# A change to a kernel

A Trainium2 kernel in raw Bass. Each change is traced through the code before it is run; then its result is given, and at the end why.

## The inputs

From the reference program:

~~~python
D_MODEL = 1024
BATCH = 1
SEQ = 256
DEPTH = 2
CHUNK = 64
Q_BLOCK = 128
HEAD_DIM = 64
ATTN_HEADS = D_MODEL // 128
CONV_GROUPS = D_MODEL // 256
HGRN_HEADS = D_MODEL // 256
CONV_WIDTH = 3
ATTN_W = ATTN_HEADS * HEAD_DIM
CONV_C = CONV_GROUPS * HEAD_DIM
HGRN_W = HGRN_HEADS * HEAD_DIM
D_MIX = ATTN_W + CONV_C + HGRN_W
IN_SIZES = (ATTN_W, ATTN_W, ATTN_W, ATTN_HEADS,
            CONV_C, CONV_C, CONV_C,
            HGRN_W, HGRN_W, HGRN_W, HGRN_W)
D_IN = sum(IN_SIZES)
IN_SPLITS = [int(v) for v in np.cumsum(IN_SIZES)[:-1]]
D_FF = (7 * D_MODEL) // 2
N_EXPERTS = 8
TOP_K = 2
N_DENSE = (DEPTH + 1) // 2
N_MOE = DEPTH // 2
EPS = 1e-6
FORGET_BIAS_MEAN = 3.0
MASK_VALUE = -1e30
MASK_LOG_DECAY = -1e4
TINY = 1e-30
GRID_W = 64
A_HEADS = 8
A_KV_HEADS = 2
A_GROUP = A_HEADS // A_KV_HEADS
A_HEAD_DIM = 64
AXIAL_THETA = 10000.0
B_HEADS = 8
B_QK_DIM = 32
B_V_DIM = 2 * B_QK_DIM
B_ROT_DIM = B_QK_DIM // 4
ROPE_THETA = 500000.0
C_HEADS = 8
C_Q_RANK = 384
def setup_inputs(seed=0):
    out = dict(first_inputs(seed))
    for name, value in second_inputs(seed + 1).items():
        if name != "x":
            out[name + "_2"] = value
    return out
def setup_inputs(seed=0):
    import zlib
    import numpy as np
    out = dict(_drawn_inputs(seed))
    spreads = {}
    factors = {'hgrn_lb_logits': 6.948,
     'moe_router_b': 4.407,
     'ln1_g_2': 6.103,
     'a_q_norm_2': 8.0,
     'a_k_norm_2': 8.0,
     'b_lambda_2': 5.302,
     'b_subln_2': 8.0,
     'c_q_norm_2': 8.0,
     'c_kv_norm_2': 8.0,
     'ln2_g_2': 3.248,
     'final_g_2': 2.739}
    for name, (base, spread) in spreads.items():
        noise = np.random.default_rng([zlib.crc32(name.encode()), seed]).standard_normal(out[name].shape)
        drawn = base * np.exp(spread * noise) if base else spread * noise
        out[name] = __import__('jax').numpy.asarray(drawn.astype(out[name].dtype))
    for name, factor in factors.items():
        out[name] = (out[name] * factor).astype(out[name].dtype)
    return out
~~~

## The kernel

This version passes the check below. Parts that the changes do not touch are left out, as marked.

~~~python
import itertools
from contextlib import ExitStack
import numpy as np
import concourse.bass as bass
from concourse import mybir
F32 = mybir.dt.float32
F32R = mybir.dt.float32r
ACT = mybir.ActivationFunctionType
ALU = mybir.AluOpType
AX = mybir.AxisListType.X
P = 128
S = 256
NT = S // P
D = 1024
DK = D // P
DEPTH = 2
HD = 64
NH = 8
SLOT = [0, 2, 1, 3]
# ... lines 20 to 28 left out
LEVELS = 8
# ... lines 30 to 37 left out
QW = NOPE + ROT
# ... lines 39 to 60 left out
TABLES1 = ("tri", "cmask", "bsum", "lmask", "onehot", "lbw")
TABLES2 = ("cosA", "sinA", "rotA", "cosB", "sinB", "rotB", "cosC", "sinC", "rotC", "selC", "selCT")
# ... lines 63 to 68 left out
class Counts:
    def __init__(self):
        self.of = {}
    def next(self, sem, k=1):
        return self.of.setdefault(sem.name, Count()).next(k)
    def now(self, sem):
        return self.of.setdefault(sem.name, Count()).n
class Heads:
    def __init__(self, pair, value, place, dst, keys=S, bias=None, decay=None, less=None):
        self.pair, self.value, self.place, self.dst = pair, value, place, dst
        self.keys, self.bias, self.decay, self.less = keys, bias, decay, less
class Projection:
    def __init__(self, dst, tokens=False, scale=1.0, func=ACT.Copy, then=None, layer=None, wide=None):
        self.dst, self.tokens, self.scale, self.func = dst, tokens, scale, func
        self.then, self.layer, self.wide = then, layer, wide
def build(nc, io):
    ctx = ExitStack()
    with ctx:
        def sem(name):
            return ctx.enter_context(nc.semaphore(name))
        x_loaded, small_loaded, tables_loaded, stored = (
            sem(n) for n in ("x_loaded", "small_loaded", "tables_loaded", "out_stored"))
        raw_landed = [sem(f"raw_landed{i}") for i in range(RAW)]
        hi_ready, lo_ready, unit_used = sem("hi_ready"), sem("lo_ready"), sem("unit_used")
        consts_set, act_chain, dve_chain = sem("consts_set"), sem("act_chain"), sem("dve_chain")
# ... lines 94 to 102 stand in the diff
                             "hn_applied"))
        scored, biased, max_ready, exped, probs_ready, turned, pt_ready, mixed, mixed_out = (
            sem(n) for n in ("scored", "biased", "max_ready", "exped", "probs_ready", "turned", "pt_ready",
# ... lines 106 to 139 left out
        top = (nc.sbuf_base + 63) // 64 * 64
        def at(name, shape, offset, dtype=F32):
            return nc.alloc_sbuf_tensor_at(name, shape, dtype, offset=offset)
# ... lines 143 to 147 left out
        class Region:
            def __init__(self, start):
                self.top = start
            def put(self, name, shape, dtype=F32):
                t = at(name, shape, self.top, dtype)
                self.top += rows(shape)
                return t
        base = Region(top)
# ... lines 156 to 158 left out
        xT = base.put("xT", [P, DK, S])
        slow_raw = at("slow_raw", [P, UNIT], base.top)
        hT = base.put("hT", [P, DK, S])
        at_hhi = base.top
        hhi = base.put("hhi", [P, DK, S], F32R)
        at_hlo = base.top
        hlo = base.put("hlo", [P, DK, S], F32R)
# ... lines 166 to 176 stand in the diff
        selw = base.put("selw", [P, DK, 16])
        stat = base.put("stat", [P, PB, 8])
        overflow = base.put("overflow", [1, 1], mybir.dt.int32)
        arena = base.top
        PS = ctx.enter_context(nc.psum_tensor("PS", [P, 8, 512], F32))
        def banks(b, n):
            return PS[:, b:b + n, :].rearrange("p b c -> p (b c)")
        def pair(t, i):
            return t[:, 2 * i:2 * i + 2, :].rearrange("p t s -> p (t s)")
        def flat(t):
            return t[:].rearrange("p t s -> p (t s)")
        c1 = Region(arena)
        tri = c1.put("tri", [P, NT, S])
        iota = c1.put("iota", [P, P])
        at_moe = c1.top
# ... lines 192 to 197 stand in the diff
        yT = c1.put("yT", [P, DK, S])
        rgs = c1.put("rgs", [P, 2, S])
        rw = Region(c1.top)
        cx = rw.put("cx", [P, 2, S])
# ... lines 202 to 207 left out
        rd = Region(rw.top)
        rk = rd.put("rk", [P, 2, S])
        rkt = rd.put("rkt", [P, NT, S])
        lf = rd.put("lf", [P, NT, S])
        lf2 = rd.put("lf2", [P, NT, S])
        cy = rd.put("cy", [P, 2, S])
        ra = Region(rd.top)
        pb1 = [ra.put(f"pb1{i}", [P, 4, S]) for i in range(PB)]
# ... lines 216 to 222 stand in the diff
        rh = Region(rd.top)
        qe = [rh.put(f"qe{t}", [P, 2, LEVELS, P]) for t in range(NT)]
        ke = [rh.put(f"ke{t}", [P, 2, LEVELS, P]) for t in range(NT)]
        aT = rh.put("aT", [P, NT, 512])
        aX = hT[:, 2:4, :].rearrange("p t s -> p (t s)")
        am = hT[:, 0:2, :].rearrange("p t s -> p (t s)")
        ry = Region(rw.top)
# ... lines 230 to 249 left out
        r = Region(at_places)
        ohi = r.put("ohi", [P, D], F32R)
        olo = r.put("olo", [P, D], F32R)
        rows_hi_T = at("rows_hi_T", [P, NT, D], at_hhi, F32R)
        rows_lo_T = at("rows_lo_T", [P, NT, D], at_hlo, F32R)
        slots = small[:, 384:400]
# ... lines 256 to 262 stand in the diff
        soft = c2.top
        rp = Region(soft)
        pb2 = [rp.put(f"pb2{i}", [P, 4, S]) for i in range(PB)]
        pt2 = [rp.put(f"pt2{i}", [P, 4, NT, P]) for i in range(2)]
        r = Region(soft)
        chi = r.put("chi", [P, 5, S], F32R)
        clo = r.put("clo", [P, 5, S], F32R)
        r = Region(soft)
        y2hi = r.put("y2hi", [P, 12, S], F32R)
        y2lo = r.put("y2lo", [P, 12, S], F32R)
        r = Region(rp.top)
# ... lines 274 to 310 left out
        def fox_heads(l):
            jobs = []
            for t in range(NT):
                for c in range(2):
                    def head(i, c=c):
                        return 4 * c + SLOT[i]
                    def operands(i, t=t, head=head):
                        h = head(i)
                        lo = HD * (h % 2)
                        return (qkT[lo:lo + HD, h // 2, t * P:(t + 1) * P],
# ... lines 321 to 327 stand in the diff
                        dst=yT[:, 2 * c:2 * c + 2, t * P:(t + 1) * P]))
            return jobs
        def axial_heads():
            jobs = []
            for t in range(NT):
                for c in range(2):
                    def operands(i, t=t, c=c):
                        h, lo = 4 * (i // 2) + 2 * c + i % 2, HD * (i // 2)
                        return qa[lo:lo + HD, h % 4, t * P:(t + 1) * P], qa[lo:lo + HD, 4, :]
                    jobs.append(Heads(operands,
                                      value=lambda i, b: va[:, b, i // 2 * HD:(i // 2 + 1) * HD],
                                      place=lambda i: (HD * (i % 2), i // 2),
                                      dst=y2[:, c:4:2, t * P:(t + 1) * P]))
            return jobs
        def four_heads(t, c, operands, value, y_tiles, less=None):
            return Heads(lambda i: operands(4 * c + SLOT[i], t),
                         value=value and (lambda i, b: value(4 * c + SLOT[i], b)),
                         place=lambda i: (HD * (SLOT[i] % 2), SLOT[i] // 2),
                         dst=y2[:, y_tiles + 2 * c:y_tiles + 2 * c + 2, t * P:(t + 1) * P], less=less)
        def diff_heads():
            jobs = []
            for t in range(NT):
                for c in range(2):
                    for part in range(2):
                        def operands(h, t, part=part):
                            lo = HD * (h % 2) + 32 * part
# ... lines 354 to 371 left out
        def sync_program(sp):
            def load(s):
                if s >= RAW:
                    sp.wait_ge(lo_ready, s - RAW + 1)
                if U_FIRST <= s < U_SECOND:
                    src = io["wm"][MOE_ORDER[s - U_FIRST]]
                else:
                    src = io["ws"][s if s < U_FIRST else s - U_MOE]
                sp.dma_start(raw[s % RAW][:], src).then_inc(raw_landed[s % RAW], 16)
            sp.dma_start(xT[:], io["xT"]).then_inc(x_loaded, 16)
            sp.dma_start(v1[:], io["v1"]).then_inc(x_loaded, 16)
            load(0)
            load(1)
            for name, t in (("v2", v2), ("vx", vx), ("selT", selT), ("ident", ident), ("selw", selw), ("iota", iota)):
                sp.dma_start(t[:], io[name]).then_inc(small_loaded, 16)
            for name, t in zip(TABLES1, (tri, cmask, bsum, lmask, onehot, lbw)):
                sp.dma_start(t[:], io[name]).then_inc(small_loaded, 16)
            for s in range(2, U_SECOND + RAW):
                load(s)
            sp.wait_ge(expert_added, 4 * NE)
            flag = sp.value_load(overflow[0:1, 0:1], min_val=0, max_val=1)
            with sp.If(flag > 0):
                for r in range(1, ROUNDS):
                    with sp.Fori(0, NE) as e:
                        for i in range(PER_G * GE):
                            n = (r - 1) * U_MOE + i
                            sp.wait_ge(over_used, e * (PER_G * GE) + (n + 1))
                            sp.dma_start(slow_raw[:], io["wm"][bass.ds(e * (PER_G * GE) + i, 1), :, :].rearrange(
                                "a p n -> p (a n)")).then_inc(over_landed, 16)
                sp.wait_ge(over_added, 4 * NE * (ROUNDS - 1))
            for name in TABLES2:
                sp.dma_start(tables[name][:], io[name]).then_inc(tables_loaded, 16)
            for s in range(U_SECOND + RAW, U_ALL):
                load(s)
            for j in range(DK // 2):
                sp.wait_ge(h_scaled, 4 * 8 + j + 1)
                sp.dma_start(io["out"][:, 2 * j:2 * j + 2, :], hT[:, 2 * j:2 * j + 2, :]).then_inc(stored, 16)
            sp.wait_ge(stored, 16 * (DK // 2))
        def scalar_program(act):
# ... lines 411 to 413 left out
            def after(sem, k=1):
                act.wait_ge(sem, C.next(sem, k))
            def step(ins):
                ins.then_inc(act_chain, 1)
                act.wait_ge(act_chain, C.next(act_chain))
            def split_hi(s):
# ... lines 420 to 422 left out
                act.activation(whi[s % SPLIT][:], raw[s % RAW][:], ACT.Copy).then_inc(hi_ready, 1)
# ... lines 424 to 428 left out
            def norm(i, split=True):
                for j in range(DK // 2):
# ... lines 431 to 434 left out
                    act.activation(hT[:, 2 * j:2 * j + 2, :], xT[:, 2 * j:2 * j + 2, :], ACT.Square).then_inc(squared, 1)
                after(summed)
                act.activation(rstd, PS[:, SUMS, 0:S], ACT.Sqrt, bias=epsc[:], scale=1.0 / D).then_inc(rooted, 1)
                for j in range(DK // 2):
                    C.next(h_scaled)
                    if split:
                        act.wait_ge(h_scaled, C.now(h_scaled))
                        act.activation(hhi[:, 2 * j:2 * j + 2, :], hT[:, 2 * j:2 * j + 2, :], ACT.Copy).then_inc(h_hi, 1)
            def out_of(bank, dst, scale=1.0, func=ACT.Copy, wide=None):
                act.wait_ge(unit_used, take())
                src = PS[:, bank, :] if wide is None else PS[:, bank, :].rearrange("p (t c) -> p t c", t=wide)
                act.activation(dst, src, func, scale=scale).then_inc(drained, 1)
# ... lines 447 to 453 left out
            def head_norm(src, nt, rows_, scale, sq):
                act.activation(sq, src, ACT.Square).then_inc(hn_squared, 1)
                fill()
                after(hn_summed)
                act.activation(rs[0:rows_, :], PS[0:rows_, SUMS, 0:S], ACT.Sqrt, bias=epsc[0:rows_, :],
                               scale=scale).then_inc(hn_rooted, 1)
                fill()
            def attention(jobs, pbs, pts, fill_every=1):
# ... lines 462 to 464 left out
                for n in range(len(jobs) + 2):
                    if n < len(jobs):
                        j, pb, b, w = jobs[n], pbs[n % PB], 2 * (n % 2), jobs[n].keys
                        sp = PS[:, b:b + 2, :].rearrange("p b (h k) -> p b h k", h=2)
                        m, z = stat[:, n % PB, 0:4], stat[:, n % PB, 4:8]
                        if n >= PB:
                            act.wait_ge(turned, turned_before + turns[n - PB + (jobs[n - PB].value is None)])
# ... lines 472 to 477 left out
                    if n >= 2 and jobs[n - 2].value:
                        after(mixed)
                        act.activation(jobs[n - 2].dst, PS[:, 6, 0:2 * P].rearrange("p (t q) -> p t q", t=2),
                                       ACT.Copy).then_inc(mixed_out, 1)
# ... lines 482 to 484 left out
                    if 1 <= n <= len(jobs) and jobs[n - 1].value:
# ... lines 486 to 490 left out
                        act.activation(pts[k % 2][:, :, 0:kb, :], tp[:, :, 0:kb, :], ACT.Copy).then_inc(pt_ready, 1)
                        k += 1
            def decays():
                act.wait_ge(drained, C.now(drained))
                act.activation(flat(lf), flat(zf), ACT.Sigmoid).then_inc(z_sigmoid, 1)
                act.activation(flat(rkt), flat(zf), ACT.Sigmoid, scale=-1.0).then_inc(z_sigmoid, 1)
# ... lines 497 to 499 left out
            def first_mixer(l):
# ... lines 501 to 505 left out
                if l == 0:
                    after(lb_shifted)
                    act.activation(lbw[:], lbw[:], ACT.Exp).then_inc(lb_exped, 1)
                z, a, e = (ft[:, i, :].rearrange("p (t h) -> p t h", t=NT) for i in range(3))
                after(flogit_taken)
                step(act.activation(a, z, ACT.Abs))
                step(act.activation(e, a, ACT.Exp, scale=-1.0))
                act.activation(a, e, ACT.Ln, bias=1.0).then_inc(softplus_done, 1)
# ... lines 514 to 520 stand in the diff
                attention(fox_heads(l), pb1, pt1)
                fill(len(fillers))
                after(rk_turned)
                act.activation(flat(rk), PS[:, 6, :], ACT.Copy).then_inc(rk_ready, 1)
# ... lines 525 to 528 left out
                act.activation(aX.rearrange("p (b s) -> p b s", b=2), PS[:, 0:2, 0:2 * P], ACT.Copy).then_inc(cross_taken, 1)
                after(hgrn_done)
                act.activation(pair(yT, 3), PS[:, 5, :], ACT.Copy).then_inc(hgrn_taken, 1)
                after(hgrn_taken)
                act.wait_ge(mixed_out, C.now(mixed_out))
                after(conv_ready)
                head_norm(yT[:], DK, 16, 1.0 / HD, hT[:])
                for j in range(DK // 2):
# ... lines 537 to 539 left out
                    act.activation(yhi[:, 2 * j:2 * j + 2, :], yT[:, 2 * j:2 * j + 2, :], ACT.Copy).then_inc(y_hi, 1)
                for j in range(DK // 2):
                    take()
            def swiglu():
                def up(g):
# ... lines 545 to 549 left out
                    act.activation(ahi[i][:], sil[i][:].rearrange("p (t s) -> p t s", t=2), ACT.Copy).then_inc(ff_hi, 1)
# ... lines 551 to 555 left out
            def routed(r):
                for i in range(16):
                    es, k, b = slice(4 * (i // DK), 4 * (i // DK) + 4), i % DK, i % 4 * 2
                    after(gathered)
                    act.activation(xghi[:, es, k, :], PS[:, b, :].rearrange("p (e s) -> p e s", e=4),
                                   ACT.Copy).then_inc(taken_act, 1)
                after(places_turned)
                act.activation(pm[:].rearrange("p e s -> p (e s)"), banks(0, 4), ACT.Copy).then_inc(places_taken, 1)
# ... lines 564 to 606 left out
            def second_mixer(l):
# ... lines 608 to 641 left out
                for i in range(2):
                    act.wait_ge(unit_used, take())
                    act.activation(qc[0:QW, 4 * i:4 * i + 4, :],
                                   banks(4 + 2 * i, 2).rearrange("p (h s) -> p h s", s=S)[0:QW, :, :], ACT.Copy,
                                   scale=QW ** -0.5).then_inc(drained, 1)
# ... lines 647 to 710 left out
        def vector_program(dve):
# ... lines 712 to 714 left out
            def after(sem, k=1):
                dve.wait_ge(sem, C.next(sem, k))
            def step(ins):
                ins.then_inc(dve_chain, 1)
                dve.wait_ge(dve_chain, C.next(dve_chain))
            def split_lo(s):
                dve.wait_ge(hi_ready, s + 1)
                dve.tensor_tensor(wlo[s % SPLIT][:], raw[s % RAW][:], whi[s % SPLIT][:].bitcast(F32),
                                  ALU.subtract).then_inc(lo_ready, 1)
# ... lines 724 to 728 left out
            def norm(i, split=True):
# ... lines 730 to 732 left out
                for j in range(DK // 2 + 1):
# ... lines 734 to 738 left out
                    if j and split:
                        ts = slice(2 * j - 2, 2 * j)
                        after(h_hi)
                        dve.tensor_tensor(hlo[:, ts, :], hT[:, ts, :], hhi[:, ts, :].bitcast(F32),
                                          ALU.subtract).then_inc(h_ready, 1)
# ... lines 744 to 752 left out
                    if f.then == "conv":
                        short_conv(f.layer)
# ... lines 755 to 761 stand in the diff
                    after(hn_spread)
                    for t in range(t0, min(t0 + 2, nt)):
                        ins = dve.scalar_tensor_tensor(
                            out=dst[:, t, :], in0=dst[:, t, :], scalar=gain(t),
                            in1=PS[:, b, (t - t0) * S:(t - t0 + 1) * S], op0=ALU.mult, op1=ALU.mult)
                    ins.then_inc(hn_applied, 1)
                    C.next(hn_applied)
            def rope(buf, nt, n, which, tmp):
# ... lines 770 to 775 left out
                dve.tensor_tensor(tmp, out[0:n, 0:nt, :], wide(sin), ALU.mult).then_inc(rope_taken, 1)
# ... lines 777 to 780 left out
            def attention(jobs, pbs, fill_every=1):
# ... lines 782 to 784 left out
                for n in range(len(jobs) + 2):
                    if n < len(jobs):
                        j, pb, b, w = jobs[n], pbs[n % PB], 2 * (n % 2), jobs[n].keys
                        sp = PS[:, b:b + 2, :].rearrange("p b (h k) -> p b h k", h=2)
                        m, z = stat[:, n % PB, 0:4], stat[:, n % PB, 4:8]
                        after(scored)
                        if j.bias:
                            if n >= PB:
                                dve.wait_ge(turned, turned_before + turns[n - PB])
                            for i in range(4):
                                col, mask = j.bias(i)
# ... lines 796 to 805 left out
                    if n < len(jobs):
# ... lines 807 to 817 left out
                        if j.value is None:
                            dve.wait_ge(probs_ready, C.now(probs_ready))
            def lower_bounds():
# ... lines 821 to 824 left out
                dve.tensor_tensor(b, b, m, ALU.subtract).then_inc(lb_shifted, 1)
# ... lines 826 to 834 left out
            def short_conv(l):
                w = vec1(l, "conv").rearrange("p (t j) -> p t j", t=2)
                dve.wait_ge(drained, C.now(drained))
# ... lines 838 to 844 left out
                dve.tensor_tensor(pair(yT, 2), flat(cb), flat(cy), ALU.mult).then_inc(conv_ready, 1)
# ... lines 846 to 857 left out
            def first_mixer(l):
# ... lines 859 to 865 left out
                fb = vec1(l, "fbias").unsqueeze(1).to_broadcast([P, NT, NH])
                after(flogit_done)
                dve.tensor_tensor(z, PS[:, 6, 0:NT * NH].rearrange("p (t h) -> p t h", t=NT), fb,
                                  ALU.add).then_inc(flogit_taken, 1)
# ... lines 870 to 877 stand in the diff
                for t in range(NT):
                    if t == 0:
                        decayed(0)
                    for v in range(LEVELS):
                        b = v % 4 * 2
                        after(level_done)
                        mask = lmask[:, v, :].unsqueeze(1).unsqueeze(1).to_broadcast([P, 2, 2, P])
                        dst = aT[:, t, :] if v == 0 else am
                        dve.tensor_tensor(dst.rearrange("p (b g s) -> p b g s", b=2, g=2),
                                          PS[:, b:b + 2, 0:2 * P].rearrange("p b (g s) -> p b g s", g=2), mask,
                                          ALU.mult).then_inc(level_masked, 1)
# ... lines 889 to 896 left out
                dve.wait_ge(hn_applied, C.now(hn_applied))
                dve.tensor_tensor(pair(yT, 3), pair(yT, 3), flat(rgs), ALU.mult).then_inc(y_gated, 1)
                for j in range(DK // 2):
                    ts = slice(2 * j, 2 * j + 2)
                    after(y_hi)
                    dve.tensor_tensor(ylo[:, ts, :], yT[:, ts, :], yhi[:, ts, :].bitcast(F32),
                                      ALU.subtract).then_inc(y_split, 1)
# ... lines 904 to 918 left out
            def swiglu():
                def up(g):
# ... lines 921 to 925 left out
                    dve.tensor_tensor(sil[i][:], sil[i][:], PS[:, 5 + 2 * i, :], ALU.mult).then_inc(act_mult, 1)
                    after(ff_hi)
                    dve.tensor_tensor(alo[i][:], sil[i][:].rearrange("p (t s) -> p t s", t=2),
                                      ahi[i][:].bitcast(F32), ALU.subtract).then_inc(ff_ready, 1)
# ... lines 930 to 1060 left out
            def second_mixer(l):
# ... lines 1062 to 1086 left out
                dve.tensor_tensor(clo[:], cc[:, 0:5, :], chi[:].bitcast(F32), ALU.subtract).then_inc(latent_ready, 1)
# ... lines 1088 to 1094 left out
                for n in range(3):
                    after(y_hi)
                    dve.tensor_tensor(y2lo[:, 4 * n:4 * n + 4, :], y2[:, 4 * n:4 * n + 4, :],
                                      y2hi[:, 4 * n:4 * n + 4, :].bitcast(F32), ALU.subtract).then_inc(y_split, 1)
                for jj in range(2):
                    for n in range(3):
# ... lines 1101 to 1103 left out
                        for i in range(2):
                            dst = pair(mg, 2 * jj + i)
                            dve.tensor_tensor(dst if n == 0 else gs[i][:], pair(sg, 4 * n + 2 * jj + i),
                                              PS[:, b + i, :], ALU.mult).then_inc(gated, 1)
# ... lines 1108 to 1115 left out
                    for i in range(2):
                        after(merged_hi)
                        ts = slice(4 * jj + 2 * i, 4 * jj + 2 * i + 2)
                        dve.tensor_tensor(mlo[:, ts, :], mg[:, ts, :], mhi[:, ts, :].bitcast(F32),
                                          ALU.subtract).then_inc(merged_ready, 1)
                project_to_x()
            def relu_ffn():
                def up(g):
# ... lines 1124 to 1126 left out
                    dve.tensor_tensor(rl[i][:], rl[i][:], rl[i][:], ALU.mult).then_inc(relu_squared, 1)
                    after(ff_hi)
                    dve.tensor_tensor(blo[i][:], rl[i][:].rearrange("p (t s) -> p t s", t=2),
                                      bhi[i][:].bitcast(F32), ALU.subtract).then_inc(ff_ready, 1)
# ... lines 1131 to 1137 left out
            dve.memset(ones[:], 1.0).then_inc(consts_set, 1)
            dve.memset(epsc[:], EPS).then_inc(consts_set, 1)
            after(x_loaded, 32)
            split_lo(0)
            split_lo(1)
            norm(0)
            after(small_loaded, 16 * 12)
            first_mixer(0)
            norm(1)
            swiglu()
            norm(2)
            first_mixer(1)
            norm(3, split=False)
# ... lines 1151 to 1156 left out
                for r in range(1, ROUNDS):
                    over_round(r)
            for l in range(DEPTH):
                norm(4 + 2 * l)
                if l == 0:
                    after(tables_loaded, 16 * len(TABLES2))
                second_mixer(l)
                norm(5 + 2 * l)
                relu_ffn()
            norm(8, split=False)
        def tensor_program(pe):
            C = Counts()
# ... lines 1169 to 1172 left out
            def after(sem, k=1):
                pe.wait_ge(sem, C.next(sem, k))
            def empty(b, n, sem):
                emptied[b:b + n] = [(sem, C.next(sem))] * n
            def claim(b, n=1):
                for sem, value in dict.fromkeys(x for x in emptied[b:b + n] if x):
                    pe.wait_ge(sem, value)
                emptied[b:b + n] = [None] * n
            def mm(out, a, b, start, stop):
                return pe.matmul(out, a, b, start=start, stop=stop, skip_group_check=True)
# ... lines 1183 to 1235 left out
            def head_norm(nt, sel_of, selT_of, rows_, sq, banks4):
                fill()
                claim(SUMS)
                after(hn_squared)
                for t in range(nt):
                    ins = mm(PS[0:rows_, SUMS, 0:S], sel_of(t), sq[:, t, :], t == 0, t == nt - 1)
                ins.then_inc(hn_summed, 1)
                empty(SUMS, 1, hn_rooted)
                fill()
                after(hn_inverse)
                for t0 in range(0, nt, 2):
# ... lines 1247 to 1253 stand in the diff
                out = banks(0, (nt + 1) // 2).rearrange("p (t s) -> p t s", s=S)
                for t in range(nt):
                    ins = mm(out[0:n, t, :], tables["rot" + which][0:n, 0:n], buf[:, t, :], True, True)
# ... lines 1257 to 1259 left out
            def attention(jobs, pbs, pts, fill_every=1):
                before = C.now(probs_ready)
                C.next(probs_ready, len(jobs))
                turns = weighs = 0
                for n in range(len(jobs) + 2):
                    if n < len(jobs):
# ... lines 1266 to 1276 stand in the diff
                            C.next(exped)
                        else:
                            empty(b, 2, exped)
                    if n >= 2 and jobs[n - 2].value:
                        j, pt = jobs[n - 2], pts[weighs % 2]
# ... lines 1282 to 1292 stand in the diff
                        fill()
                    if 1 <= n <= len(jobs) and jobs[n - 1].value:
                        j = jobs[n - 1]
                        buf = pbs[(n - 1 - (j.less is not None)) % PB]
# ... lines 1297 to 1305 left out
            def first_mixer(l):
# ... lines 1307 to 1310 left out
                    unit_tok(4 + i, hhi, hlo)
                    empty(4 + i, 1, drained)
                fillers.extend(waiting_projections1(l))
                if l == 0:
                    after(small_loaded, 16 * 12)
                wf = vec1(l, "wf").rearrange("p (k h) -> p k h", k=DK)
                claim(6)
                pe.wait_ge(h_scaled, C.now(h_scaled))
                for t in range(NT):
                    for k in range(DK):
                        ins = mm(PS[:, 6, t * NH:(t + 1) * NH], hT[:, k, t * P:(t + 1) * P], wf[:, k, :],
                                 k == 0, k == DK - 1)
                ins.then_inc(flogit_done, 1)
                empty(6, 1, flogit_taken)
                claim(6)
                claim(7)
                after(lsf_ready)
                for t in range(NT):
                    for b in range(t + 1):
                        mm(PS[:, 6, t * NH:(t + 1) * NH], tri[:, b, t * P:(t + 1) * P], lsf[:, b, :], b == 0, b == t)
# ... lines 1331 to 1341 stand in the diff
                claim(6)
                after(decays_ready)
                kp = PS[:, 6, :].rearrange("p (g s) -> p g s", g=2)
                for g in range(2):
                    for t in range(NT):
                        ins = pe.transpose(kp[:, g, t * P:(t + 1) * P], rkt[:, t, g * P:(g + 1) * P], ident[:])
# ... lines 1348 to 1357 left out
                for t in range(NT):
                    after(decayed_ready)
                    for v in range(LEVELS):
                        b = v % 4 * 2
                        claim(b, 2)
                        for h in range(4):
                            lo, g = HD * (h % 2), h // 2
# ... lines 1365 to 1371 left out
                for h in range(4):
                    lo, g = HD * (h % 2), h // 2
# ... lines 1374 to 1379 left out
                pe.wait_ge(cross_taken, C.now(cross_taken))
                for h in range(4):
                    lo = HD * (h % 2)
                    for t in range(NT):
                        out = PS[lo:lo + HD, 5, (h // 2) * S + t * P:(h // 2) * S + (t + 1) * P]
                        hs = slice((h % 2 * 2 + h // 2) * P, (h % 2 * 2 + h // 2 + 1) * P)
                        vs = slice(h * HD, (h + 1) * HD)
                        if t:
                            mm(out, ri[:, 0, vs], aX[:, hs], True, False)
# ... lines 1389 to 1395 stand in the diff
                for j in range(DK // 2):
                    unit_T(j, hi, lo)
# ... lines 1398 to 1428 left out
            def router():
# ... lines 1430 to 1432 left out
                pe.wait_ge(h_scaled, C.now(h_scaled))
# ... lines 1434 to 1494 left out
            def experts():
# ... lines 1496 to 1532 left out
                for n in range(1, NG):
                    up(n)
                    if n % GE == 1 and n > 1:
                        pe.wait_ge(out_lo, C.now(out_lo))
# ... lines 1537 to 1544 left out
                pe.wait_ge(out_lo, C.now(out_lo))
# ... lines 1546 to 1575 left out
                    pe.wait_ge(over_added, e * 4 + ((r - 1) * NE * 4 + 4))
            def second_mixer(l):
                for i in range(3):
# ... lines 1579 to 1585 stand in the diff
                pe.wait_ge(hn_applied, qa_done)
                rope(qa[:, 0:5, :], 5, P, "A")
                after(rope_done)
                claim(4)
                for t in range(NT):
                    ins = pe.transpose(PS[:, 4, t * P:(t + 1) * P], qa[:, 5, t * P:(t + 1) * P], ident[:])
                ins.then_inc(va_turned, 1)
                empty(4, 1, va_ready)
                pe.wait_ge(va_ready, C.now(va_ready))
                attention(axial_heads(), pb2, pt2)
                fill(max(0, len(fillers) - 15))
                qkb_done = C.now(drained)
                fill()
                claim(0, 4)
                pe.wait_ge(drained, qkb_done)
# ... lines 1601 to 1609 stand in the diff
                C.next(rope_done)
                fill(len(fillers))
                after(latent_ready)
# ... lines 1613 to 1680 left out
                    over_round(r)
            emptied[0:8] = [None] * 8
            for l in range(DEPTH):
                norm(4 + 2 * l)
                if l == 0:
                    after(tables_loaded, 16 * len(TABLES2))
                second_mixer(l)
                norm(5 + 2 * l)
                relu_ffn()
            norm(8, split=False)
        with nc.Block() as block:
            block.sync(sync_program)
# ... lines 1693 to 1695 left out
def constants():
# ... lines 1697 to 1702 left out
    bsum = np.zeros((P, NT, LEVELS, P), f)
    lmask = np.zeros((P, LEVELS, P), f)
# ... lines 1705 to 1727 left out
    row, col = angles(pos // 64, 32, 10000.0), angles(pos % 64, 32, 10000.0)
# ... lines 1729 to 1731 left out
    for which, (n, sp) in spans.items():
# ... lines 1733 to 1742 left out
    selw = np.zeros((P, DK, 16), f)
# ... lines 1744 to 1760 left out
def pack(inp):
# ... lines 1762 to 1798 left out
    two = lambda v: np.concatenate([v, v])[:, None]
# ... lines 1800 to 1807 left out
    v2 = []
# ... lines 1809 to 1821 left out
def kernel(**inputs):
# ... lines 1823 to 1826 left out
    io = {k: nc.dram_tensor(f"in_{k}", a.shape, F32, kind="ExternalInput").ap() for k, a in arrays.items()}
    io["out"] = nc.dram_tensor("out_T", (P, DK, S), F32, kind="ExternalOutput").ap()
# ... lines 1829 to 1832 left out
~~~

## The check

Each version is built for the chip and then run in the instruction-level simulator with its race detector on. The run must end, and the outputs must be finite and agree with the reference within bounds. A version can fail by a data race, a semaphore race, a deadlock, NaN or inf, wrong values, a read of memory that it has not written, or a refusal by the build. The simulator fills memory that was never written with NaN and refuses most reads of bytes that still belong to an earlier tile.

## Change 1, to the kernel above

~~~diff
--- before.py
+++ after.py
@@ -94,9 +94,9 @@
         squared, summed, rooted = sem("squared"), sem("summed"), sem("rooted")
         h_scaled, h_hi, h_ready, x_added = sem("h_scaled"), sem("h_hi"), sem("h_ready"), sem("x_added")
         drained = sem("projection_drained")
-        flogit_done, flogit_taken, softplus_done, lsf_ready, dcum_done, decay_taken = (
+        flogit_done, flogit_taken, softplus_done, lsf_ready, dcum_done, decay_taken, decay_rest = (
             sem(n) for n in ("flogit_done", "flogit_taken", "softplus_done", "lsf_ready", "dcum_done",
-                             "decay_taken"))
+                             "decay_taken", "decay_rest"))
         lb_shifted, lb_exped = sem("lb_shifted"), sem("lb_exped")
         hn_squared, hn_summed, hn_rooted, hn_inverse, hn_spread, hn_applied = (
             sem(n) for n in ("hn_squared", "hn_summed", "hn_rooted", "hn_inverse", "hn_spread",
@@ -166,11 +166,14 @@
         v1 = base.put("v1", [P, DEPTH, V1N])
         v2 = base.put("v2", [P, DEPTH, V2N])
         vx = base.put("vx", [P, 8 + 64 + 8 + 64])
+        selT_r = at("selT_r", [16, DK, P], base.top, F32R)
         selT = base.put("selT", [16, DK, P])
         ident = base.put("ident", [P, P])
         ones = base.put("ones", [P, P])
         epsc = base.put("epsc", [P, 1])
         rs = base.put("rs", [16, S])
+        rs_hi = at("rs_hi", [16, S], base.top, F32R)
+        rs_lo = at("rs_lo", [16, S], base.top + 4 * S, F32R)
         small = base.put("small", [P, 512])
         rstd = small[:, 0:S]
         qs1 = base.put("qs1", [P, 1])
@@ -192,6 +195,7 @@
         cmask = c1.put("cmask", [P, NT, S])
         bsum = c1.put("bsum", [P, NT, LEVELS * P])
         lmask = c1.put("lmask", [P, LEVELS, P])
+        onehot_r = at("onehot_r", [NH, NH, P], c1.top, F32R)
         onehot = c1.put("onehot", [NH, NH, P])
         lbw = c1.put("lbw", [P, DEPTH, S])
         lbl = c1.put("lbl", [P, DEPTH, S])
@@ -216,7 +220,8 @@
         pt1 = [ra.put(f"pt1{i}", [P, 4, NT, P]) for i in range(2)]
         qkT = ra.put("qkT", [P, 8, S])
         vtok = ra.put("vtok", [P, NT, 512])
-        nd = ra.put("nd", [NH, S])
+        nd_hi = ra.put("nd_hi", [NH, S], F32R)
+        nd_lo = ra.put("nd_lo", [NH, S], F32R)
         lsf = ra.put("lsf", [P, NT, NH])
         dq = ra.put("dq", [P, NT, NH])
         ft = ra.put("ft", [P, 3, NT * NH])
@@ -256,7 +261,9 @@
         gates = small[:, 32:48]
         gsl = small[:, 400:408]
         c2 = Region(arena)
-        tables = {n: c2.put(n, io[n].shape) for n in TABLES2}
+        tables = {n: c2.put(n, io[n].shape) for n in TABLES2[:-1]}
+        selCT_r = at("selCT_r", io["selCT"].shape, c2.top, F32R)
+        tables["selCT"] = c2.put("selCT", io["selCT"].shape)
         nlam = c2.put("nlam", [P, 4])
         y2 = c2.put("y2", [P, 12, S])
         sg = c2.put("sg", [P, 24, S])
@@ -321,7 +328,7 @@
                                 qkT[lo:lo + HD, 4 + h // 2, 0:(t + 1) * P])
                     jobs.append(Heads(
                         operands, keys=(t + 1) * P,
-                        decay=lambda i, t=t, head=head: (onehot[:, head(i), :], nd[:, 0:(t + 1) * P]),
+                        decay=lambda i, nd, t=t, head=head: (onehot_r[:, head(i), :], nd[:, 0:(t + 1) * P]),
                         bias=lambda i, t=t, head=head: (dq[:, t, head(i):head(i) + 1], cmask[:, t, 0:(t + 1) * P]),
                         value=lambda i, b, head=head: vtok[:, b, head(i) * HD:(head(i) + 1) * HD],
                         place=lambda i: (HD * (SLOT[i] % 2), SLOT[i] // 2),
@@ -514,7 +521,7 @@
                 after(dcum_done)
                 act.activation(dq[:], PS[:, 6, 0:NT * NH].rearrange("p (t h) -> p t h", t=NT),
                                ACT.Copy).then_inc(decay_taken, 1)
-                act.activation(nd[:], PS[0:NH, 7, 0:S], ACT.Copy, scale=-1.0).then_inc(decay_taken, 1)
+                act.activation(nd_hi[:], PS[0:NH, 7, 0:S], ACT.Copy, scale=-1.0).then_inc(decay_taken, 1)
                 act.wait_ge(drained, C.now(drained))
                 head_norm(qkT[:], 8, 16, 1.0 / HD, hT[:])
                 C.next(hn_applied, 4)
@@ -755,7 +762,10 @@
             def head_norm(dst, nt, rows_, gain, banks4):
                 fill()
                 after(hn_rooted)
-                dve.reciprocal(rs[0:rows_, :], rs[0:rows_, :]).then_inc(hn_inverse, 1)
+                step(dve.reciprocal(rs[0:rows_, :], rs[0:rows_, :]))
+                step(dve.tensor_copy(rs_hi[0:rows_, :], rs[0:rows_, :]))
+                dve.tensor_tensor(rs_lo[0:rows_, :], rs[0:rows_, :], rs_hi[0:rows_, :].bitcast(F32),
+                                  ALU.subtract).then_inc(hn_inverse, 1)
                 fill()
                 for t0 in range(0, nt, 2):
                     b = banks4[(t0 // 2) % len(banks4)]
@@ -870,8 +880,10 @@
                 after(softplus_done)
                 dve.scalar_tensor_tensor(out=lsf[:], in0=z, scalar=0.0, in1=a, op0=ALU.min,
                                          op1=ALU.subtract).then_inc(lsf_ready, 1)
+                after(decay_taken, 2)
+                dve.scalar_tensor_tensor(out=nd_lo[:], in0=PS[0:NH, 7, 0:S], scalar=-1.0, in1=nd_hi[:].bitcast(F32),
+                                         op0=ALU.mult, op1=ALU.subtract).then_inc(decay_rest, 1)
                 head_norm(qkT, 8, 16, lambda t: qs1[:] if t < 4 else vec1(l, "kg"), [4, 5])
-                after(decay_taken, 2)
                 attention(fox_heads(l), pb1)
                 fill(len(fillers))
                 after(rk_ready)
@@ -1247,7 +1259,9 @@
                     b = banks4[(t0 // 2) % len(banks4)]
                     claim(b)
                     for t in range(t0, min(t0 + 2, nt)):
-                        ins = mm(PS[:, b, (t - t0) * S:(t - t0 + 1) * S], selT_of(t), rs[0:rows_, :], True, True)
+                        out = PS[:, b, (t - t0) * S:(t - t0 + 1) * S]
+                        mm(out, selT_of(t), rs_hi[0:rows_, :], True, False)
+                        ins = mm(out, selT_of(t), rs_lo[0:rows_, :], False, True)
                     ins.then_inc(hn_spread, 1)
                     empty(b, 1, hn_applied)
             def rope(buf, nt, n, which):
@@ -1266,11 +1280,13 @@
                         j, b, w = jobs[n], 2 * (n % 2), jobs[n].keys
                         sp = PS[:, b:b + 2, :].rearrange("p b (h k) -> p b h k", h=2)
                         claim(b, 2)
-                        for i in range(4):
-                            out = sp[:, i // 2, i % 2, 0:w]
-                            ins = mm(out, *j.pair(i), True, j.decay is None)
-                            if j.decay:
-                                ins = mm(out, *j.decay(i), False, True)
+                        for i in (0, 2, 1, 3):
+                            ins = mm(sp[:, i // 2, i % 2, 0:w], *j.pair(i), i % 2 == 0, j.decay is None)
+                        if j.decay:
+                            for i in range(4):
+                                out = sp[:, i // 2, i % 2, 0:w]
+                                mm(out, *j.decay(i, nd_hi), False, False)
+                                ins = mm(out, *j.decay(i, nd_lo), False, True)
                         ins.then_inc(scored, 1)
                         if j.bias:
                             empty(b, 2, biased)
@@ -1282,11 +1298,14 @@
                         weighs += 1
                         claim(6)
                         after(pt_ready)
-                        for i in range(4):
-                            lo, col = j.place(i)
+                        low, high = (sorted((i for i in range(4) if j.place(i)[0] == lo), key=lambda i: j.place(i)[1])
+                                     for lo in (0, HD))
+                        for two in zip(low, high):
                             for b in range(j.keys // P):
-                                ins = mm(PS[lo:lo + HD, 6, col * P:(col + 1) * P], j.value(i, b), pt[:, i, b, :],
-                                         b == 0, b == j.keys // P - 1)
+                                for i in two:
+                                    lo, col = j.place(i)
+                                    ins = mm(PS[lo:lo + HD, 6, col * P:(col + 1) * P], j.value(i, b), pt[:, i, b, :],
+                                             b == 0, b == j.keys // P - 1)
                         ins.then_inc(mixed, 1)
                         empty(6, 1, mixed_out)
                     if n % fill_every == 0:
@@ -1331,11 +1350,11 @@
                 for b in range(NT):
                     ins = mm(PS[0:NH, 7, 0:S], lsf[:, b, :], tri[:, b, :], b == 0, b == NT - 1)
                 ins.then_inc(dcum_done, 1)
+                empty(6, 1, decay_taken)
                 C.next(decay_taken)
-                empty(6, 2, decay_taken)
-                decay_taken_now = C.now(decay_taken)
-                head_norm(8, lambda t: selw[:, t, :], lambda t: selT[:, t, :], 16, hT, [4, 5])
-                pe.wait_ge(decay_taken, decay_taken_now)
+                empty(7, 1, decay_rest)
+                head_norm(8, lambda t: selw[:, t, :], lambda t: selT_r[:, t, :], 16, hT, [4, 5])
+                pe.wait_ge(decay_rest, C.now(decay_rest))
                 pe.wait_ge(hn_applied, C.now(hn_applied))
                 attention(fox_heads(l), pb1, pt1)
                 fill(len(fillers))
@@ -1389,7 +1408,7 @@
                         ins = mm(out, ri[:, t, vs], aT[:, t, hs], t == 0, True)
                 ins.then_inc(hgrn_done, 1)
                 empty(5, 1, hgrn_taken)
-                head_norm(DK, lambda t: selw[:, t, :], lambda t: selT[:, t, :], 16, hT, [4, 5])
+                head_norm(DK, lambda t: selw[:, t, :], lambda t: selT_r[:, t, :], 16, hT, [4, 5])
                 split_in_pairs(y_split)
                 project_to_x(yhi, ylo)
             def project_to_x(hi, lo):
@@ -1579,7 +1598,7 @@
                     unit_T(4 + i % 2, hhi, hlo)
                     empty(4 + i % 2, 1, drained)
                 fillers.extend(waiting_projections2())
-                head_norm(5, lambda t: selw[:, t, :], lambda t: selT[:, t, :], 16, hT, [4, 5])
+                head_norm(5, lambda t: selw[:, t, :], lambda t: selT_r[:, t, :], 16, hT, [4, 5])
                 qa_done = C.now(hn_applied)
                 fill()
                 claim(0, 3)
@@ -1601,9 +1620,9 @@
                 rope(qkb[:], 8, P, "B")
                 after(rope_done)
                 attention(diff_heads(), pb2, pt2, fill_every=2)
-                head_norm(4, lambda t: selw[:, t, :], lambda t: selT[:, t, :], 16, hT, [4, 5])
+                head_norm(4, lambda t: selw[:, t, :], lambda t: selT_r[:, t, :], 16, hT, [4, 5])
                 fill(max(0, len(fillers) - 12))
-                head_norm(5, lambda t: tables["selC"][:, t, :], lambda t: tables["selCT"][:, t, :], 16, hT, [4, 5])
+                head_norm(5, lambda t: tables["selC"][:, t, :], lambda t: selCT_r[:, t, :], 16, hT, [4, 5])
                 fill()
                 claim(0, 1)
                 rope(cc[0:QW, 5:6, :], 1, QW, "C")
~~~

### Trace

1. The hunks, in order.
   - Semaphores: `decay_rest` is added.
   - Base region: `selT_r` (F32R over `selT`); `rs_hi` and `rs_lo` placed at `base.top`.
   - c1: `onehot_r` over `onehot`.
   - ra: `nd` becomes `nd_hi` and `nd_lo`.
   - c2: `selCT` is allocated last, with `selCT_r` over it.
   - `fox_heads`: `decay` takes `nd` as an argument.
   - Act: the second `decay_taken` write goes to `nd_hi`.
   - DVE `head_norm`: reciprocal, copy, subtract.
   - DVE `first_mixer`: the `decay_taken` wait moves earlier, and `nd_lo` is computed from bank 7.
   - PE `head_norm`: two matmuls per t.
   - PE `attention`: score order and start flags; mix order in bank 6.
   - PE `first_mixer`: bookkeeping for banks 6 and 7.
   - The call sites use `selT_r` and `selCT_r`.

2. Which bytes do `rs_hi` and `rs_lo` cover? They are placed after `rs = base.put("rs", [16, S])`, so `base.top` is where `small` is put next. `rs_hi` is `small[0:16, 0:256]`, which is `rstd`. `rs_lo` starts 4*256 = 1024 bytes later and is `small[0:16, 256:512]`, which includes `slots` (384:400) and `gsl` (400:408). `small` is 512*4 = 2048 bytes per partition, so both fit.

3. Is `rstd` alive when DVE writes `rs_hi`? `rstd` is written by Act's Sqrt in `norm` and consumed in making `hT`, which `h_scaled` announces. Act copies `hhi` only after `h_scaled`, and DVE waits `h_hi` before `hlo`, so the scaling has ended before the split norm returns. `head_norm` runs only in the two mixers, after such norms. In the other direction, the next `norm` writes `rstd` after(summed), a PE increment issued behind the spread matmuls. The Trainium skill states that matmuls start and complete in program order, so those reads are over. `gates`, `slots` and `gsl` belong to the expert phase, which lies after `first_mixer(1)` and before `second_mixer(0)`; no printed `head_norm` call falls in between. No printed line keeps `small` alive across a `head_norm`.

4. DVE chain in `head_norm`. `step(dve.reciprocal(...))` waits for its own `dve_chain` count, then `step(dve.tensor_copy(rs_hi...))` waits again, then the subtract increments `hn_inverse` once. The Trainium skill warns that a same-engine read after write is not safe without a semaphore; both steps supply one. `hn_inverse` still rises by 1 per call, matching `after(hn_inverse)`. Can a second `head_norm` overwrite `rs_hi` while PE still reads it? DVE waits `hn_rooted`, Act waits `hn_summed`, and PE raises that behind the previous spread matmuls. Closed by that chain.

5. PE spread. For each t, `mm(out, selT_of(t), rs_hi, True, False)` is followed by the `rs_lo` one with start False. Two t share a bank (256 columns each): t=1's start clears the bits of the whole bank, but t=0's hi and lo are both done by then, and data are not cleared. Operands are [16,128] and [16,256], both F32R, output 256 fp32 columns. The selector and one-hot values pass through the F32R view; the DMA writes the bytes under `selT`, `onehot` and `tables["selCT"]`, and PE waits `small_loaded` 16*12 and `tables_loaded` before reading. The aliases start at the same `top` as the put that follows them. `TABLES2[:-1]` drops exactly `selCT`, the last name, so the layout does not move. Whether the builder objects to an F32R operand whose bytes were written under an F32 name is not decided by any printed line.

6. `nd_hi` and `nd_lo`. Act writes `nd_hi = -PS[0:8,7]` and raises `decay_taken` to 2 (`dq` made it 1). DVE waits 2 and computes `PS*(-1) - nd_hi`, which is the remainder with the right sign. It has one PSUM input, which the Trainium skill allows, and partitions start at 0 throughout. Act has finished with bank 7 by then, so the two engines do not meet in it. PE returns to bank 7 through `empty(7, 1, decay_rest)`.

7. Counts. PE: `empty(6, 1, decay_taken)` records 1, `C.next` makes 2, `decay_rest` records 1. Layer 1: 3, 4, and 2. DVE waits 2, then 4. Act gives two increments per layer. Bank 6 is released after value 1, which is the `dq` read; Act's second instruction reads bank 7 only. `pe.wait_ge(decay_rest, C.now(decay_rest))` covers `nd_lo` and, since DVE waited `decay_taken` 2, `nd_hi` as well. DVE's use of `dq` follows the same wait.

8. Does moving the DVE wait before `head_norm` close a cycle? DVE raises `lsf_ready` first; PE waits for it, runs the sums and raises `dcum_done`; Act then does both copies before `act.wait_ge(drained, ...)` and its `head_norm`. None of these needs DVE's `fill()` in between. PE's own `head_norm` comes after `dcum_done`. No cycle.

9. Score order. i maps to bank b + i//2, half i%2. The order 0, 2, 1, 3 gives starts for 0 (bank b) and 2 (bank b+1). i=1 writes the other half of bank b without start: its bits were cleared by i=0, so it overwrites; i=3 likewise. Would a start on i=1 have cleared i=0's bits before the decay? Yes, and the code gives it none. The decays then add hi and lo for i=0..3, each with start False onto set bits. For w = 128 only the written columns matter. Jobs without decay simply stop.

10. Row tiles in one bank. In `fox_heads` SLOT = [0,2,1,3], so i=0,1 sit at lo=0 and i=2,3 at lo=64: adjacent 0, 2 go to different banks, and each bank sees one row tile for its pair. Axial uses `HD * (i // 2)`, the same split. The decay operands sit at partition 0; decay 0 to bank b follows i=3 in bank b+1. Bank b+1's first decay comes four matmuls (0hi, 0lo, 1hi, 1lo) after i=3, which puts it farther from the other row tile than before, when it followed immediately.

11. Mix order in bank 6. Fox: places are (0,0), (0,1), (64,0), (64,1), so low=[0,1], high=[2,3], pairs (0,2), (1,3). Axial: low=[0,2], high=[1,3]. Within a pair the outputs lie on partitions 0-63 and 64-127, so a start on one does not touch the other's quadrants; the Trainium skill makes the zero region bank times written quadrants. With keys 256 the order is 0b0, 2b0, 0b1, 2b1. The second pair's start clears the bits of column 0, whose sums are complete. The last instruction still carries `mixed`. The comprehension's `lo` is consumed by `sorted` at once, so no late binding.

12. Space: ra grows by one [8,256] fp32 row, 1024 bytes; the region total cannot be formed. In layer 1 the `nd_lo` bytes hold layer 0's `nd_lo`; their PE readers precede `dcum_done` in queue order.

13. Weighing. No fault was found. The riskiest new access is `rs_hi` over `rstd`; it closes by `h_scaled` and `h_hi` before it and `summed` after it. The interleaved score groups close by `i % 2 == 0`. What is left is the builder's view of the F32R aliases and unseen uses of `small`. The forecast is a pass.

Verdict before the run: it passes the check (chance of passing: 82 in 100).

### Result

The version read memory that it had not written, or went out of bounds.

~~~text
RuntimeError: Attempt to read data for sbuf tensor selT_r_67 (id: 24) accessed memory that's potentially conflicting with
  - selT_68 (line 142, 
~~~

## Trying a fix

The message says that a read through `selT_r_67` met bytes conflicting with `selT_68`; its list is cut after "line 142, ". `selT_r` is placed at the `base.top` where `selT` is then put, so both cover the same 8*128*4 = 4096 bytes per partition. The sync program loads `selT`, but no line writes `selT_r`; the change only made `head_norm` on PE read it. Step 5 had matching bytes and a finished DMA, but not a write under the read name. `onehot_r` and `selCT_r` have the same slip. Each needs a write through its F32R name between load and PE read. A DVE copy in place supplies it: it converts to F32R, needs no further space, and avoids a sync DMA into F32R, which the Trainium skill counts as a cast, for GpSimd only.

~~~diff
--- before.py
+++ after.py
@@ -1155,4 +1155,6 @@
             norm(0)
             after(small_loaded, 16 * 12)
+            step(dve.tensor_copy(selT_r[:], selT[:]))
+            step(dve.tensor_copy(onehot_r[:], onehot[:]))
             first_mixer(0)
             norm(1)
@@ -1173,4 +1175,5 @@
                 if l == 0:
                     after(tables_loaded, 16 * len(TABLES2))
+                    step(dve.tensor_copy(selCT_r[:], tables["selCT"][:]))
                 second_mixer(l)
                 norm(5 + 2 * l)
~~~

Each copy follows the full DMA count, and `step` waits for its end. PE reads `selT_r` and `selCT_r` after `hn_inverse` and `onehot_r` after `decay_rest`, both raised later by DVE, so no new PE wait is needed. Sizes stay as they are, and `dve_chain` grows by three matched counts. The risks are an objection to copying in place across two names, an unseen read under an old name, and a fault hidden so far, perhaps in `small`. A pass is likelier than not. Chance of passing: 77 in 100.

The patched version passed the check.

The pass confirms that the read needed a write under `selT_r`; the patched version was not run on a chip. The patch quiets the check: DVE writes the words into the F32R tensor before PE reads them, at the same addresses. If the selector and one-hot values are zeros and ones, the cast leaves them as they are and PE multiplies by the same numbers as without the copies. Most of the lines that build these constants are left out, so that rests on their names and use. All parts of the change stay, and the price is three DVE copies, each waited for at once. The copies for `onehot_r` and `selCT_r` mend the same slip, but no run tested either alone.

## Why change 1 failed

The deciding rule is in the check: most reads are refused when their bytes still belong to another tensor, and only a write under the name that is read hands them over. An address in common and a finished load do not.

Before the change the spread read `selT[:, t, :]`, under the name it was loaded by, so the question did not arise.

On a chip the addresses are the same and PE already waits `small_loaded`, so on where and when the bytes are read only the checker objects.

The trace in hindsight. Step 5 went wrong. It noted under which names the DMA writes, then called the consequence "not decided by any printed line". The check decides it: it "refuses most reads of bytes that still belong to an earlier tile". A search for a write to `selT_r` finds none, while `rs_hi` and `rs_lo`, also aliases, are written under their own names before PE reads them and stay in the patched version. Step 13 left the same point as a residue and still forecast a pass. It also ranked `rs_hi` over `rstd` as the riskiest new access, while the refused read was of `selT_r`.

Step 10 also closed loosely. Four matmuls stand between i=3 and the first decay in bank b+1, so that decay is the fifth after it, and distance is no ordering rule. The Trainium skill's page "PSUM — Partial Sum Buffer" warns about different row tiles writing one bank. The patched version keeps that score order, and its simulator pass settles nothing about the chip.

To carry over. When a change adds a second tensor over another's bytes to view them in a new dtype, look for a write under the new name that comes after the last write under the old one and before the first read; a load under the old name does not count for this checker.
